# A change to a kernel

A Trainium2 kernel in raw Bass. Each change is traced through the code before it is run; then its result is given, and at the end why.

## The inputs

From the reference program:

~~~python
D_MODEL = 1024
BATCH = 1
SEQ = 512
DEPTH = 2
N_MEM = 256
N_MIXERS = 2
N_A = (DEPTH + 1) // 2
N_B = DEPTH // 2
MIX_WIDTH = D_MODEL
MEM_HEADS = 4
MEM_HEAD_DIM = MIX_WIDTH // 4 // MEM_HEADS
MEM_WIDTH = MEM_HEADS * MEM_HEAD_DIM
MIXER_WIDTH = MIX_WIDTH - MEM_WIDTH
GLA_HEADS = 4
GLA_DV = MIXER_WIDTH // GLA_HEADS
GLA_DK = GLA_DV // 2
GLA_HK = GLA_HEADS * GLA_DK
GLA_GATE_RANK = 16
GLA_GATE_TAU = 16.0
GLA_CHUNK = 64
GLA_IN = 2 * GLA_HK + MIXER_WIDTH + GLA_GATE_RANK + MEM_WIDTH + MIX_WIDTH
DIL_GROUPS = ((128, 1), (512, 4), (2048, 16))
DIL_HEADS = 6
DIL_HEAD_DIM = MIXER_WIDTH // DIL_HEADS
DIL_IN = len(DIL_GROUPS) * 3 * MIXER_WIDTH + MEM_WIDTH + MIX_WIDTH
ROPE_THETA = 500000.0
ROPE_DIM = DIL_HEAD_DIM // 4
NORM_EPS = 1e-6
GRID_W = 64
CTX_LEN = 256
MIX_WIDTH_2 = D_MODEL
NA_HEADS = 6
NA_HEAD_DIM = 64
NA_WIDTH = NA_HEADS * NA_HEAD_DIM
NA_WIN_H = 8
NA_WIN_W = 16
NA_QBLOCK = 16
NA_STRIP = NA_QBLOCK + NA_WIN_W
DIFF_HEADS = 4
DIFF_QK_DIM = 48
def setup_inputs(seed=0):
    out = dict(first_inputs(seed))
    for name, value in second_inputs(seed + 1).items():
        if name != "x":
            out[name + "_2"] = value
    return out
def setup_inputs(seed=0):
    import zlib
    import numpy as np
    out = dict(_drawn_inputs(seed))
    spreads = {}
    factors = {'mem_norm_w': 8.0,
     'norm_w': 2.84,
     'b_gate': 2.716,
     'gla_norm_w': 5.555,
     'na_rpb_2': 8.0,
     'diff_lk2_2': 8.0,
     'conv_b_2': 6.689,
     'conv_ln_b_2': 8.0}
    for name, (base, spread) in spreads.items():
        noise = np.random.default_rng([zlib.crc32(name.encode()), seed]).standard_normal(out[name].shape)
        drawn = base * np.exp(spread * noise) if base else spread * noise
        out[name] = __import__('jax').numpy.asarray(drawn.astype(out[name].dtype))
    for name, factor in factors.items():
        out[name] = (out[name] * factor).astype(out[name].dtype)
    return out
~~~

## The kernel

This version passes the check below. Parts that the changes do not touch are left out, as marked.

~~~python
from contextlib import ExitStack
import itertools
import math
import numpy as np
import concourse.bass as bass
from concourse import mybir
ALU = mybir.AluOpType
ACT = mybir.ActivationFunctionType
F32 = mybir.dt.float32
I32 = mybir.dt.int32
F32R = mybir.dt.float32r
AX_X = mybir.AxisListType.X
AX_XY = mybir.AxisListType.XY
P = 128
D = 1024
KT = D // P
T = 512
TT = T // P
NMEM = 256
CT = NMEM // P
EPS = 1e-6
BANK = 512
BANKS = 8
WCOLS = 512
WSLOTS = 3
WNARROW = 384
MODC = 384
MODS = 3 * D // MODC
GROUP = 32
GROUPS = P // GROUP
UNITS = 4
B_UNITS = 6
MH, MD = 4, 64
GH, GK, GV = 4, 96, 192
GCHUNK = 64
GRANK = 16
GTAU = 16.0
BH, BD = 6, 128
BG = 3
DIL = 4
NH, ND = 6, 64
GRID_W, GRID_H = 64, 8
NQB = 4
STRIP = 32
DH, DD, DV = 4, 48, 96
DPAD = 64
CW = 256
CF = CW // P
TAPS = 31
HALO = TAPS // 2
ROW = T + NMEM + 3 * HALO
KEYS = T + NMEM
NEG = -1e30
C_NK, C_NV, C_DK, C_DV, C_NQ, C_NG, C_DQ, C_DG, C_CA, C_CB, C_CG = (
    0, 384, 768, 1152, 1536, 1920, 2304, 2688, 3072, 3328, 3584)
A_Q, A_K, A_V, A_G, A_M, A_GATE = 0, 384, 768, 1536, 1552, 1808
V_C, V_MEM, V_NORM, V_GPRE, V_GPOST, V_GLA, V_SUB, V_CB, V_LG, V_LB = 0, 16, 24, 40, 56, 72, 75, 81, 85, 89
V_BM = 93
V_EARLY = V_GLA
V_ROWS = V_BM + 2 * 3 * D // P
CW_ROWS = 2 * TAPS
STRIP_START = (0, 8, 24, 32)
BIAS_KIND = (0, 1, 1, 2)
BIAS_OFF = (0, -8, -16)
RPB = NH * 15 * 31
RPB_PAD = 16
# ... lines 67 to 76 left out
    own = np.where(k <= q, 0.0, NEG)
# ... lines 78 to 96 left out
    for kind, block in enumerate((0, 1, 3)):
# ... lines 98 to 103 left out
def schedule():
    s = []
    add = lambda readers, *key: s.append((key, readers))
# ... lines 107 to 161 left out
    def modulation():
        n = next(chunk_no)
        if n:
            l, j = divmod(n - 1, MODS)
            add("v", "modC", l, j)
            if j == MODS - 1:
                add("", "modT", l)
        if n < 2 * MODS:
            add("v", "mod", *divmod(n, MODS))
# ... lines 171 to 194 left out
    for l in range(2):
# ... lines 196 to 202 left out
        else:
            add("v" * 8, "hT", "C1")
            add("aaa", "nk", l)
        add(lat_ctx * 3, "nq", l)
        add("av" * 3, "nvF", l)
# ... lines 208 to 226 left out
        queries = [(lat_ctx, "dF", l, "q", g) for g in range(3)]
        values = [("av", "dF", l, "v", g) for g in range(3)]
        add("v", "nPV", l, NH - 1)
        for p in range(3):
# ... lines 231 to 237 left out
            add(*keys[p])
            add("", "taps", l, "k", p)
            if both:
                for h in before if p else ():
                    add("v", "cPV", l, h)
                for h in pair:
                    add("a", "cT", l, h)
        add(*queries[0])
        add("", "taps", l, "q", 0)
        if both:
            for h in (4, 5):
                add("v", "cPV", l, h)
        add(*queries[1])
        add("v" * (2 + both), "cvT", l)
        add(*queries[2])
        add("aa" * (1 + both), "cvZ", l)
        for g in range(3):
            add(*values[g])
            for t in range(2 * g, 2 * g + 2):
                add("v" if t < TT else "a", "dP", l, "k", t)
                if t:
                    add("a", "dX", l, "k", t - 1)
        first = diff_tiles(l)[0]
        add("v" if first < TT else "a", "dP", l, "q", first)
        add("a", "dX", l, "k", TT + CT - 1)
        for t in range(TT + CT):
            add("av"[t % 2], "dv", l, t)
        add("a", "dX", l, "q", first)
        diff_stage(add, l)
    out, n, split = [], 0, 0
    count = lambda part: sum(split_jobs(key) for key, _ in part)
    wide = [i for i, (key, _) in enumerate(s) if key in (("wout", "A"), ("wout", "B"), ("hcT", 1))]
    bounds = [count(s[:i]) for i in wide] + [count(s)]
    heads = count(s[:[key for key, _ in s].index(("Bproj", 1, 0))])
    for key, readers in s:
        if key == ("Aw", 1):
            out.append((("split", 0), ""))
            split = 1
        units = B_UNITS if heads <= n < bounds[1] else UNITS
        if split_jobs(key) or key in (("hT", "B"), ("hT", "C0"), ("hcT", 1)) or (key[0] == "BS" and key[1] + 1 < BH):
            while split < min(n + units - (key[0] in ("Bproj", "BS") or key == ("hcT", 1)), min(b for b in bounds if b > n)):
                out.append((("split", split), ""))
                split += 1
            n += split_jobs(key)
        out.append((key, readers))
        if key[0] == "Bproj" and key[1] > 0:
            while split < min(n + units - (key[2] > 0), min(b for b in bounds if b > n)):
                out.append((("split", split), ""))
                split += 1
    return out
def split_jobs(key):
    if key[0] in ("nq", "nvF", "Bproj") or key == ("nk", 0) or key == ("nkc", 1):
        return 3
    return {"gate": 1, "dF": 1, "cv": 2, "qm": 2, "Aproj": 2}.get(key[0], 0)
def split_banks(key, n):
    if key[0] == "cv":
        return [(0, 0), (1, 0), (0, 1), (1, 1)][:n]
    groups = split_jobs(key)
    if key[0] == "nk":
        return [(g, 0) for g in range(n)]
    if key[0] == "nkc":
        return [(g, 1) for g in range(n)]
    if key[0] in ("nq", "nvF", "gate", "dF") and n == 2 * groups:
        return [(g, c) for g in range(groups) for c in range(2)]
    return [(g, 0) for g in range(groups)]
def diff_tiles(l):
    return ([TT + t for t in range(CT)] if l == 0 else []) + list(range(TT))
def diff_items(l):
    return [(t, h) for t in diff_tiles(l) for h in range(DH)]
def diff_stage(add, l):
    tiles, items = diff_tiles(l), diff_items(l)
    todo = []
    turns = [(what, t) for t in tiles[1:] for what in ("dP", "dX")]
    def projected(u):
        add("v", "doT", l, u)
        todo.extend((u, half, piece) for half in range(2) for piece in range(2))
    def project():
        u, half, piece = todo.pop(0)
        add("a" if piece else "", "yo", l, u, half, piece)
    for n in range(len(items) + 2):
        for what, t in turns[n:n + 1]:
            add("v" if what == "dP" and t < TT else "a", what, l, "q", t)
        if n >= 2:
            t, h = items[n - 2]
            i = tiles.index(t)
            if h == 1 and i:
                projected(tiles[i - 1])
            add("a", "dT", l, t, h)
        if n < len(items):
            add("aa", "dS", l, *items[n])
        if n >= 2:
            if h == 0 and i:
                add("", "oN", l, tiles[i - 1])
            if h == 1 and i > 1:
                add("", "yx", l, tiles[i - 2])
            if h == 2 and i > 1 and l == 0:
                add("", "nx", tiles[i - 2])
            if todo:
                project()
            add("v" if h == DH - 1 else "", "dPV", l, t, h)
        if n == len(items) and l == 0:
            add("vvvv", "hcT", 1)
    before, last = tiles[-2:]
    project()
    add("", "oN", l, last)
    projected(last)
    add("", "yx", l, before)
    project()
    project()
    if l == 0:
        add("", "nx", before)
    project()
    project()
    add("", "yx", l, last)
    if l == 0:
        add("", "nx", last)
        add("vvv", "nkc", 1)
def fixed_banks(key, i):
    kind = key[0]
    if kind == "dS":
        return (2 * i, 2 * i + 1) if key[2] < TT else (2 * i,)
    if kind == "dT":
        return (4, 5) if key[2] < TT else (4,)
    if kind == "dPV":
        return (6,)
    if kind in ("doT", "yo"):
        return (7,)
    if kind in ("dP", "dX") and key[2] == "q" and key[3] != diff_tiles(key[1])[0]:
        return (7,) if key[1] else (5,) if kind == "dP" else (3,)
    if key == ("hcT", 1):
        return (i,)
    if key == ("nkc", 1):
        return (i,)
    return None
def hybrid_stack_kernel(nc, ins, consts, out):
    steps = schedule()
    base, readers, order_of = {}, [], {}
    for n, (key, who) in enumerate(steps):
        base[key] = len(readers)
        order_of[key] = n
        readers += list(who)
    ordinal, seen = [], {"a": 0, "v": 0}
    for who in readers:
        seen[who] += 1
        ordinal.append(seen[who])
    njobs = {key: len(who) for key, who in steps}
    held, earlier, last_job = [], [], [-1 - i for i in reversed(range(BANKS))]
    for key, who in steps:
        for i in range(len(who)):
            at_ = fixed_banks(key, i) or (min(range(BANKS), key=lambda b: last_job[b]),)
            earlier.append(sorted({last_job[b] for b in at_ if last_job[b] >= 0}))
            for b in at_:
                last_job[b] = len(held)
            held.append(at_)
    mem_scale = MD ** -0.5
    dil_scale = BD ** -0.5
    diff_scale = DD ** -0.5
    lam_init = [0.8 - 0.6 * math.exp(-0.3 * l) for l in range(2)]
    with ExitStack() as ctx:
        def sb(name, shape, dt=F32):
            return ctx.enter_context(nc.sbuf_tensor(name, shape, dt))
        def sem(name):
            return ctx.enter_context(nc.semaphore(name))
        def dram(name, shape):
            return nc.dram_tensor(name, shape, F32, kind="Internal").ap()
        arena_cols = 29696
        with (nc.sbuf_tensor("arena", [P, arena_cols], F32) as arena, nc.sbuf_tensor("hT", [P, KT, T], F32) as hT,
              nc.sbuf_tensor("wring", [P, WSLOTS, KT * WCOLS], F32) as wring,
              nc.sbuf_tensor("branch", [P, KT, T], F32) as branch):
            pass
        arena_r = sb("arena_r", [P, arena_cols], F32R)
        hT_r = sb("hT_r", [P, KT, T], F32R)
        wring_r = sb("wring_r", [P, WSLOTS, KT * WCOLS], F32R)
        branch_r = sb("branch_r", [P, KT, T], F32R)
        def at(off, *dims, parts=P):
            n = math.prod(dims)
            v = arena[0:parts, off:off + n]
            if len(dims) == 1:
                return v
            names = "abcde"[:len(dims)]
            sizes = {c: d for c, d in zip(names[1:], dims[1:])}
            return v.rearrange(f"p ({' '.join(names)}) -> p {' '.join(names)}", **sizes)
# ... lines 420 to 430 left out
        def stats(*dims):
            n = math.prod(dims)
            v = stat[:, cols[0]:cols[0] + n]
            cols[0] += n
            if len(dims) == 1:
                return v
            names = "abcde"[:len(dims)]
            sizes = {c: d for c, d in zip(names[1:], dims[1:])}
            return v.rearrange(f"p ({' '.join(names)}) -> p {' '.join(names)}", **sizes)
# ... lines 440 to 494 left out
        cxcn = at(14336, CT, D)
        fw = at(16384, D)
        nkT = at(10240, 3, T)
        nqT = at(11776, 3, T)
        nqcT = at(13312, 3, NMEM)
        nkcT = at(14336, 3, NMEM)
        vstrip = at(15104, NQB, 2, NH * ND)
        vctx = at(18176, CT, NH * ND)
        bias = at(18944, 2, 3, GRID_H * STRIP)
        dkT = at(13312, DH, T + NMEM)
        dv = at(16384, TT + CT, DH * DV)
        cxn1 = at(22784, TT, D)
        dstage = at(25856, 2, 2 * DH, DPAD)
        dswap = dil_mask[:, :].rearrange("p (h d) -> p h d", d=DD)
        csig = at(25600, T)
        u = at(27008, CF, ROW)
        y = [at(28664, ROW - 2 * HALO), at(26112, ROW - 2 * HALO)]
        nprob = at(0, NQB, BANK)
        nprobT = at(2048, NQB, 4, P)
        vnat = at(2304, TT, NH * ND)
        nvF = [at(0, 3, T), at(1536, 3, NMEM)]
        dF = {"q": [at(0, 3, T), at(3072, 3, NMEM)], "k": [at(1536, 3, T), at(18944, 3, NMEM)],
              "v": [at(10240, 3, T), at(11776, 3, NMEM)]}
        cprob = at(15104, 2, CT, NMEM)
        cprobT = at(16128, 2, CT, NMEM)
        dqT = [at(10240, DH, T), at(12288, DH, NMEM)]
        hflat = hT[:, :, :].rearrange("p k t -> p (k t)")
        dprob = [hflat[:, i * 1536:(i + 1) * 1536].rearrange("p (s k) -> p s k", s=2) for i in range(2)]
        dprob.append(at(18688, 2, T + NMEM))
        dwT = at(20480, 2, TT + CT, P)
        otok = at(22016, 2, DH * DV)
        czn = [at(28664, TT, CW), at(26112, CT, CW)]
        csilu = [at(27008, CF, T), at(28032, CF, NMEM)]
        gmul = at(27008, 2, D)
        ytmp = hflat[:, 3072:4096]
# ... lines 530 to 541 left out
        psum = ctx.enter_context(nc.psum_tensor("psum", [P, BANKS, BANK], F32))
        psum_full = sem("psum_full")
        evac = {"a": sem("evac_scalar"), "v": sem("evac_vector")}
        w_full = [sem(f"w_full{i}") for i in range(WSLOTS)]
        vecs_in, vecs2_in, gla_in, const_in, mem_in, x_in = (sem(n) for n in (
            "vecs_in", "vecs2_in", "gla_in", "const_in", "mem_in", "x_in"))
# ... lines 548 to 562 left out
        fw_in, xc_in, x_final, x_saved, x_back, pads_zero, lam_in, lam_dots, lam_exps, lam_ready = (sem(n) for n in (
            "fw_in", "xc_in", "x_final", "x_saved", "x_back", "pads_zero", "lam_in", "lam_dots", "lam_exps",
            "lam_ready"))
# ... lines 566 to 574 left out
        def bank(key, i):
            return psum[:, held[base[key] + i][0]]
        def claim(pe, key, i):
            for n in earlier[base[key] + i]:
                pe.wait_ge(evac[readers[n]], ordinal[n])
            return bank(key, i)
        def full(eng, key, i):
            eng.wait_ge(psum_full, base[key] + i + 1)
            return bank(key, i)
        def read_by_pe(eng, key):
            eng.wait_ge(psum_full, base[key] + njobs[key])
        def evacuated(eng, key, i=-1):
            n = base[key] + i % njobs[key]
            eng.wait_ge(evac[readers[n]], ordinal[n])
        def cols_of(w, c0, n):
            return w.rearrange("(k p) c -> p k c", p=P)[:, :, c0:c0 + n]
# ... lines 591 to 614 left out
        for l in range(2):
            w2, wo2 = ins["w_in_2"][l], ins["w_out_2"][l]
            for name, c0, n, last in (
                    ("nk", C_NK, 384, ("nk", 1) if l else ("nkc", 0)), ("nq", C_NQ, 384, ("nq", l)), ("nv", C_NV, 384, ("nvF", l)),
                    ("cb", C_CB, 256, ("cv", l, 1)), ("ca", C_CA, 256, ("cv", l, 1)),
                    ("g0", C_NG, 384, ("gate", f"C{l}", 2)), ("g1", C_DG, 384, ("gate", f"C{l}", 5)),
                    ("g2", C_CG, 256, ("gate", f"C{l}", 7)),
                    ("dk", C_DK, 384, ("dF", l, "k", 2)), ("dq", C_DQ, 384, ("dF", l, "q", 2)),
                    ("dv", C_DV, 384, ("dF", l, "v", 2))):
                chunks.append(((name, l), cols_of(w2, c0, n), n, last))
            chunks += [(("yo", l, n), cols_of(wo2, n * 512, 512), 512, ("yo", l, TT - 1, n, 1))
                       for n in range(2)]
        chunk_at = {name: n for n, (name, *_) in enumerate(chunks)}
        def chunk(pe, name):
            n = chunk_at[name]
            pe.wait_ge(w_full[n % WSLOTS], loaded(n))
            return slot(n)
        def loads(n):
            return 3 if chunks[n][0][0] == "Bproj" else 1
        def slot(n):
            c = chunks[n][2]
            return wring[:, n % WSLOTS, 0:KT * c].rearrange("p (k c) -> p k c", c=c)
        def loaded(n):
            return 16 * sum(loads(m) for m in range(n % WSLOTS, n + 1, WSLOTS))
        def slot4(n):
            return wring[:, n % WSLOTS, 0:KT * 384].rearrange("p (k s c) -> p k s c", s=3, c=BD)
        def gate_chunk(ph, i):
            if ph == "A":
                return ("gate", ph, i // 3), (i % 3) * P
            if ph == "B":
                n = (i >= 3) + (i >= 5)
                return ("gate", ph, n), (i - (0, 3, 5)[n]) * P
            return (f"g{i // 3}", int(ph[1])), (i % 3) * P
        split_list = [(key, g) for key, _ in steps for g in range(split_jobs(key))]
        split_at = {job: n for n, job in enumerate(split_list)}
        before_mem = split_at[("Bproj", 1, 0), 0]
        split_starts = [("wout", "A"), ("wout", "B"), ("hcT", 1)]
        split_bounds = [sum(split_jobs(key) for key, _ in steps[:order_of[start]]) for start in split_starts]
        def split_place(n):
            if n < split_bounds[0]:
                return (n + 1) % UNITS
            if n < before_mem:
                return n % UNITS
            if n < split_bounds[1]:
                return (n - before_mem) % B_UNITS
            l = int(n >= split_bounds[2])
            end = (split_bounds[2], len(split_list))[l]
            third, *wide = (chunk_at[name] % WSLOTS for name in (("dv", l), ("yo", l, 0), ("yo", l, 1)))
            if n >= end - 3:
                return (WSLOTS, third, WSLOTS)[n - end + 3]
            if l == 0:
                return n % UNITS
            third, *wide = (chunk_at[name] % WSLOTS for name in (("nk", 1), ("yo", 0, 0), ("yo", 0, 1)))
            return (third, WSLOTS, WSLOTS + 1, *wide)[(n - split_bounds[2]) % (UNITS + 1)]
        def head_split(n):
            return before_mem <= n < split_bounds[1]
        def split_room(n):
            u = split_place(n) - WSLOTS
            if n < split_bounds[0]:
                return 28672
            if n < before_mem:
                return 26112
            if n < split_bounds[1]:
                return (4096, 5120, 13312)[u]
            return 24576 if n < split_bounds[2] else 6144 + KT * P * u
        av_hi = [arena_r[:, off:off + n * c].rearrange("p (k c) -> p k c", c=c)
                 for off, n, c in ((23440, KT, 384), (10240, KT - 1, 384 + GRANK), (26512, 1, 384 + GRANK))]
        def av_parts(i):
            at_ = chunk_at["Av", min(i, 1)]
            c, k = chunks[at_][2], ((0, KT), (0, KT - 1), (KT - 1, KT))[i]
            rest = wring_r[:, at_ % WSLOTS, 0:KT * c].rearrange("p (k c) -> p k c", c=c)
            return at_, slot(at_)[:, k[0]:k[1]], av_hi[i], rest[:, k[0]:k[1]]
        def av_pair(half, k):
            i = 0 if half == 0 else 1 + k // (KT - 1)
            j = k - (KT - 1) * (i == 2)
            _, _, hi, rest = av_parts(i)
            return hi[:, j], rest[:, j]
        wide_keys = [key[1:] for key, _ in steps if key[0] == "wide"]
        out_list = [(*key[1:4], k) for key, _ in steps if key[0] == "outs" for k in key[4]]
        def wide_parts(name, l, n, q):
            at_ = chunk_at[name, l, n]
            room = wide_room[name, l][4 * n + q]
            part = lambda ring: ring[:, at_ % WSLOTS, 2 * q * WCOLS:(2 * q + 2) * WCOLS]
            return at_, part(wring), arena_r[:, room:room + 2 * WCOLS], part(wring_r)
        def wide_hi_count(name, l, n, q):
            return 4 * wide_keys.index((name, l, n)) + q + 1
        def wide_lo_count(name, l, n, q):
            return 2 * wide_keys.index((name, l, n)) + q // 2 + 1
        def out_count(name, l, st, k):
            return out_list.index((name, l, st, k)) + 1
        def last_use(n):
            key, g = split_list[n]
            if key == ("nk", 0) or key == ("nkc", 1):
                key = ("nkc", 0) if key[1] == 0 else ("nk", 1)
            last = max(i for i, (group, _) in enumerate(split_banks(key, njobs[key])) if group == g)
            return base[key] + last + 1
        def split_weights(n):
            key, g = split_list[n]
            kind, l = key[:2]
            if kind == "gate":
# ... lines 715 to 750 left out
        def hi_at(key, k):
            return KT * hi_keys.index(key) + k + 1
# ... lines 753 to 786 left out
        def stage_at(key):
            return stages.index(key)
        def stage_key(n):
            return ("dX", *stages[n][1:])
        def roped_at(key):
            return roped.index(key)
        all_diff = [(l, t, h) for l in range(2) for t, h in diff_items(l)]
        def diff_at(l, t, h):
            return all_diff.index((l, t, h))
        def diff_step(kind, n):
            return (kind, *all_diff[n])
        def diff_tile(l, t):
            return l * (TT + CT) + diff_tiles(l).index(t)
        def o_order(l, t):
            return diff_tile(l, t) + 1
        def halves(t, half):
            if t < TT:
                return psum[:, 2 * half:2 * half + 2, 0:KEYS // 2]
            return psum[:, 2 * half, 0:NMEM]
        def yo_at(l, t):
            return t - TT if t >= TT else CT + t if l == 0 else TT + CT + t
        def ln_pair(l, i):
            return 3 * l + i
        def bprob_tile(g, n):
            if g == 0:
                return bprob[:, P:2 * P] if n == 0 else bprob[:, 2 * n * P:(2 * n + 2) * P]
            return bprob[:, (4 + 4 * g + n) * P:(5 + 4 * g + n) * P]
        def dil_tile(g, n):
            if g == 0:
                return 3 + n // 2, (n % 2) * 2 * P, P if n == 0 else 0
            return 4 + g, n * P, P * g
        def self_bias(pool, l, h):
            if (l, h) == (0, 0):
                pool.wait_ge(const_in, 48)
            pool.wait_ge(bias_in[h % 2], 16 * GRID_H * ((l * NH + h) // 2 + 1))
            v = bias[:, h % 2]
            nc.gpsimd.tensor_tensor(v, v, na_mask[:, :, :], ALU.add).then_inc(bias_ready, 1)
        PT_BANKS = ((0, 4), (4, 3), (7, 4), (11, 4))
        PT_TILES = (1, 2, 3, 4, 5, 6, 7, 8, 9, 10, 11, 12, 13, 14, 15)
        DS_BANK = {0: (0, 0), 1: (1, 0), 2: (0, 1), 3: (1, 1), 4: (3, 0), 5: (2, 0), 6: (3, 1)}
        DS_LAST = (2, 3, 5, 6)
        VECS_IN = 16 * 7
        VECS2_IN = 16 * 21
        X_SAVED = (16, 16 * (1 + TT))
        def mod_key(n):
            return ("mod", *divmod(n, MODS))
        block = ctx.enter_context(nc.Block())
        def sync_items():
            items = []
            for n in range(len(chunks)):
                name = chunks[n][0]
                free = order_of[chunks[n - WSLOTS][3]] if n >= WSLOTS else -1
                if name[:2] == ("wout", "A"):
                    free = order_of[("gate", "A", 7)]
                if name[:2] == ("wout", "B"):
                    free = order_of[("Bproj", BH - 1, BG - 1)]
                if name[0] == "yo":
                    free = max(free, order_of[("dF", name[1], "q", 2)])
                if name == ("nk", 1):
                    free = order_of[("dF", 0, "v", 2)]
                items.append((free, "chunk", n))
            items.append((order_of[("gate", "A", 7)], "x_again", None))
            items.append((order_of[("gate", "B", 7)], "x0_back", None))
            for n in range(2 * MODS):
                items.append((order_of[mod_key(n - 1) if n else ("mPV", "B")], "mod", n))
            for h in range(BH):
                items.append((order_of[mod_key(3 * h)] + 0.5, "stats", h))
            for l in range(2):
                items.append((order_of[("nv", l)], "strips", l))
                for kind in range(3):
                    n = 3 * l + kind
                    items.append((order_of[("BS", n - 1) if n else ("Bproj", 0, 0)], "ebias", (l, kind)))
                for h in range(NH):
                    free = ("wout", "B") if l == 0 else ("yo", 0, TT - 1, 1, 1)
                    items.append((order_of[free if h < 2 else ("nS", l, h - 2)], "bias", (l, h)))
                last_q = ("dP", l, "q", TT - 1)
                items.append((order_of[last_q], "x_back", (l, last_q)))
                items.append((order_of[("dF", l, "v", 2)], "gmul", l))
            return sorted(items, key=lambda i: i[0])
        @block.sync
        def _(sp):
            def late_vectors():
                n_vec = 0
                def piece(r, c, src):
                    sp.dma_start(vrows2[r - V_EARLY:r - V_EARLY + src.shape[0], c:c + src.shape[1]], src).then_inc(vecs2_in, 16)
                    return 1
                gla_w = ins["gla_norm_w"]
                n_vec += piece(V_GLA, 0, gla_w[:, 0:128])
# ... lines 875 to 877 left out
                for l in range(2):
                    sw = ins["diff_subln_g_2"][l:l + 1]
                    for r in range(3):
                        f = r * P
                        while f < (r + 1) * P:
                            e = f % DV
                            n = min(DV - e, (r + 1) * P - f)
                            n_vec += piece(V_SUB + 3 * l + r, f - r * P, sw[:, e:e + n])
                            f += n
# ... lines 887 to 902 left out
            sp.wait_ge(vecs_in, VECS_IN)
            for _, what, arg in sync_items():
                if what == "chunk":
                    name, src, c, last = chunks[arg]
                    if arg >= WSLOTS:
                        last = chunks[arg - WSLOTS][3]
# ... lines 909 to 915 left out
                    for i in range(loads(arg)):
                        dst, part = (slot(arg), src) if loads(arg) == 1 else (slot4(arg)[:, :, i], src[:, :, i])
                        sp.dma_start(dst, part).then_inc(w_full[arg % WSLOTS], 16)
                    if arg == 0:
                        sp.dma_start(x, ins["x"][0].rearrange("(t p) d -> p t d", p=P)).then_inc(x_in, 16)
# ... lines 921 to 997 left out
            def chained(ins):
                count["chain"] += 1
                ins.then_inc(pool_chain, 1)
                pool.wait_ge(pool_chain, count["chain"])
            def root(rs, ss, n, done):
                chained(nc.gpsimd.tensor_scalar(rs, ss, 1.0 / n, EPS, ALU.mult, ALU.add))
                width = rs.shape[1]
                nc.gpsimd.tensor_tensor(rs, rs, minus_half[:, 0:width], ALU.pow).then_inc(done, 1)
            def norm_roots(ph, t):
                _, _, _, ss, rs = norms[ph]
                pool.wait_ge(sq_done, norm_no[ph, t])
                root(rs[:, t:t + 1], ss[:, t:t + 1], D, rstd_ready)
# ... lines 1010 to 1119 left out
        def _(act):
            count = {"chain": 0}
            def chained(ins):
                count["chain"] += 1
                ins.then_inc(act_chain, 1)
                act.wait_ge(act_chain, count["chain"])
            def free(ins):
                ins.then_inc(evac["a"], 1)
            def move(out, in_, scale=1.0):
                return nc.scalar.activation(out, in_, ACT.Copy, scale=scale)
            def square(ph, t):
                src, dst, _, ss, _ = norms[ph]
                if ph == "c1":
                    dst = cxn1
                nc.scalar.activation(dst[:, t], src[:, t], ACT.Square, accum_out=ss[:, t:t + 1]).then_inc(sq_done, 1)
            def rows(r, src, n):
                act.dma_start(vrows[r:r + n, :], src).then_inc(vecs_in, 16)
# ... lines 1137 to 1143 left out
            for key, _ in steps:
# ... lines 1145 to 1157 left out
                elif kind == "split":
                    n = key[1]
                    at_, w, hi, _ = split_weights(n)
                    act.wait_ge(w_full[at_ % WSLOTS], loaded(at_))
                    split_place_free(act, n)
                    move(hi, w).then_inc(split_hi, 1)
                elif kind == "Aw":
                    for i in ((0,), (1, 2))[key[1]]:
                        at_, w, hi, _ = av_parts(i)
                        act.wait_ge(w_full[at_ % WSLOTS], loaded(at_))
                        move(hi, w).then_inc(av_rounded, 1)
                elif kind == "wide":
                    name, l, n = key[1:]
                    read_by_pe(act, ("Ao", GH - 1) if l == "A" else ("BS", BH - 1))
                    for q in range(4):
                        at_, w, hi, _ = wide_parts(name, l, n, q)
                        if q == 0:
                            act.wait_ge(w_full[at_ % WSLOTS], loaded(at_))
                        move(hi, w).then_inc(wide_hi, 1)
                elif kind == "outs":
# ... lines 1178 to 1326 left out
                elif kind == "BPV":
# ... lines 1328 to 1330 left out
                    free(move(bo12.rearrange("p (i b) -> p b i", b=DIL), full(act, key, 1)[:, :].rearrange("p (b i) -> p b i", b=DIL)))
                elif kind == "nk":
                    for j in range(3):
                        free(move(nkT[:, j], full(act, key, j)[:, :]))
# ... lines 1335 to 1338 left out
                elif kind == "dF":
                    l, what, g = key[1:]
                    free(move(dF[what][0][:, g], full(act, key, 0)[:, :]))
                elif kind == "nv":
                    for t in range(TT):
# ... lines 1344 to 1351 left out
                    for st, n in ((0, T), (1, NMEM))[0:njobs[key] // 2]:
                        if st:
                            evacuated(act, key, 1)
                        elif f:
                            evacuated(act, ("cv", key[1], f - 1))
                        free(nc.scalar.activation(csig[:, 0:n], full(act, key, 2 * st)[:, 0:n], ACT.Sigmoid))
                elif kind == "dP":
                    l, what, t = key[1:]
                    if t >= TT:
                        n = stage_at(key)
                        if n >= 2:
                            read_by_pe(act, stage_key(n - 2))
                        free(move(dstage[:, n % 2, :, 0:DD], full(act, key, 0)[:, 0:384].rearrange("p (h d) -> p h d", d=DD)))
                elif kind == "dX":
                    l, what, t = key[1:]
                    dst = dkT[:, :, t * P:(t + 1) * P] if what == "k" else dqT[t // TT][:, :, (t % TT) * P:(t % TT + 1) * P]
                    free(move(dst, full(act, key, 0)[:, :].rearrange("p (h q) -> p h q", q=P)))
                elif kind == "dv" and key[2] % 2 == 0:
                    free(move(dv[:, key[2]], full(act, key, 0)[:, 0:384]))
                elif kind == "nS":
                    l, h = key[1:]
                    act.wait_ge(na_negmax, l * NH + h + 1)
                    for n in range(NQB):
                        nc.scalar.activation(nprob[:, n, 0:256], nprob[:, n, 0:256], ACT.Exp, bias=n_neg[:, n:n + 1],
                                             accum_out=n_s[:, 0, n:n + 1])
# ... lines 1377 to 1448 left out
        def _(dve):
            count = {"chain": 0}
            taps = [0, 0]
            def chained(ins_):
                count["chain"] += 1
                ins_.then_inc(dve_chain, 1)
                dve.wait_ge(dve_chain, count["chain"])
            def free(ins_):
                return ins_.then_inc(evac["v"], 1)
            def mul(out, a, b):
                return nc.vector.tensor_tensor(out, a, b, ALU.mult)
            def scaled(out, a, s):
                return nc.vector.tensor_scalar(out, a, s, None, ALU.mult)
            def norm_scale(ph, t):
                src, dst, _, _, rs = norms[ph]
                dve.wait_ge(rstd_ready, norm_no[ph, t])
                scaled(dst[:, t], src[:, t], rs[:, t:t + 1]).then_inc(xn_ready, 1)
# ... lines 1466 to 1484 left out
            def diff_combine(n):
                l, t, h = all_diff[n]
                evacuated(dve, ("dS", l, t, h))
                rec, s, w = d_rec[:, diff_tile(l, t) % 2, :, h], d_s[:, n % 4], d_w[:, n % 4]
                chained(nc.vector.reciprocal(rec, s))
                chained(nc.vector.scalar_tensor_tensor(w, s[:, 0:1], lam[:, l:l + 1], rec[:, 1:2], ALU.mult, ALU.mult))
                width = KEYS if t < TT else NMEM
                p1, p2 = dprob[n % 3][:, 0, 0:width], dprob[n % 3][:, 1, 0:width]
                nc.vector.scalar_tensor_tensor(p1, p2, w, p1, ALU.mult, ALU.add).then_inc(diff_w, 1)
            for key, _ in steps:
# ... lines 1495 to 1601 left out
                elif kind == "Aproj":
# ... lines 1603 to 1617 left out
                    last = by_chunk(t3)[:, :, GCHUNK - 1:GCHUNK].to_broadcast([GK, T // GCHUNK, GCHUNK])
                    nc.vector.tensor_tensor(by_chunk(t4), last, by_chunk(t3), ALU.subtract).then_inc(gla_cum, 1)
                    dve.wait_ge(gla_exps, 3 * h + 3)
                    nc.vector.tensor_copy(gdec[:, h], by_chunk(t1)[:, :, GCHUNK - 1])
# ... lines 1622 to 1652 left out
                    def mem_normalise(i):
                        evacuated(dve, key, i)
                        chained(nc.vector.reciprocal(m_rec[:, ph, i], m_sum[:, ph, i]))
                        mul(mprob[:, i], mprob[:, i],
                            m_rec[:, ph, i].unsqueeze(2).to_broadcast([P, 2, NMEM])).then_inc(mem_probs, 1)
# ... lines 1658 to 1683 left out
                        free(nc.vector.scalar_tensor_tensor(branch[:, f], full(dve, key, f)[:, :],
                                                            vec[:, V_GLA + f % 3:V_GLA + f % 3 + 1], branch[:, f],
                                                            ALU.mult, ALU.mult))
                elif kind == "wout":
                    ph = key[1]
                    if ph == "A":
                        dve.wait_ge(x_in, 32)
                    if ph == "B":
                        dve.wait_ge(x0_back, 16)
                    if ph == "B":
                        read_by_pe(dve, ("BPV", BH - 1))
                        dve.wait_ge(dil_out, BH)
                        nc.vector.memset(dstage[:, :, :, DD:], 0.0)
                        for t in range(CT):
                            norm_scale("c0", t)
                        dve.wait_ge(fw_in, 16)
                    for t in range(TT):
                        for n in range(2):
                            cut = x[:, t, n * BANK:(n + 1) * BANK]
                            free(nc.vector.tensor_tensor(cut, full(dve, key, 2 * t + n)[:, :], cut, ALU.add))
                        if ph == "B":
                            dve.wait_ge(rstd_ready, norm_no["F", t])
                            nc.vector.scalar_tensor_tensor(x[:, t], x[:, t], norms["F"][4][:, t:t + 1], fw,
                                                           ALU.mult, ALU.mult).then_inc(x_final, 1)
                            norm_scale("C0", t)
                    if ph == "A":
                        for t in range(TT):
                            norm_scale("B", t)
                elif kind == "Bproj":
                    h, g = key[1:]
                    if h >= 2:
                        read_by_pe(dve, ("BS", h - 2))
                    if (h, g) == (0, 0):
                        dve.wait_ge(rope_in, 16)
# ... lines 1718 to 1728 left out
                    else:
                        free(nc.vector.tensor_copy(dst.rearrange("p (b i) -> p b i", b=DIL),
                                                   b[:, :].rearrange("p (i b) -> p b i", b=DIL)))
                elif kind == "BS":
                    h = key[1]
                    p = h % 2
# ... lines 1735 to 1813 left out
                elif kind == "dF":
                    l, what, g = key[1:]
                    if njobs[key] == 2:
                        free(nc.vector.tensor_copy(dF[what][1][:, g], full(dve, key, 1)[:, 0:NMEM]))
                elif kind == "nv":
                    for t in range(CT):
# ... lines 1820 to 1824 left out
                    f = key[2]
                    for st in range(njobs[key] // 2):
                        n, c = ((T, HALO), (NMEM, T + 2 * HALO))[st]
                        evacuated(dve, key, 2 * st)
                        free(mul(u[:, f, c:c + n], full(dve, key, 2 * st + 1)[:, 0:n], csig[:, 0:n]))
                elif kind == "dP":
                    l, what, t = key[1:]
                    if t < TT:
                        n = stage_at(key)
                        if n >= 2:
                            read_by_pe(dve, stage_key(n - 2))
                        b = full(dve, key, 0)[:, 0:384]
                        st = dstage[:, n % 2, :, 0:DD]
                        cos = diff_rope[:, 0, t].unsqueeze(1).to_broadcast([P, 2 * DH, DD])
                        chained(mul(st, b.rearrange("p (h d) -> p h d", d=DD), cos))
                        pairs = b.rearrange("p (h a r d) -> p h a r d", h=2 * DH, a=2, r=2)
                        swap = dswap.rearrange("p h (a r d) -> p h a r d", a=2, r=2)
                        sin = diff_rope[:, 1, t].rearrange("p (a r d) -> p a r d", a=2, r=2)
                        for r in range(2):
                            ins_ = mul(swap[:, :, :, r], pairs[:, :, :, 1 - r],
                                       sin[:, :, r].unsqueeze(1).to_broadcast([P, 2 * DH, 2, DD // 4]))
                        free(ins_)
                        evacuated(dve, key)
                        nc.vector.tensor_tensor(st, st, dswap, ALU.add).then_inc(diff_staged, 1)
                        dve.wait_ge(diff_staged, roped_at(key) + 1)
                elif kind == "dv":
                    if key[2] % 2:
                        free(nc.vector.tensor_copy(dv[:, key[2]], full(dve, key, 0)[:, 0:384]))
                elif kind == "nS":
                    l, h = key[1:]
# ... lines 1855 to 1937 left out
                elif kind == "oN":
# ... lines 1939 to 1941 left out
                    v = otok[:, m % 2].rearrange("p (h d) -> p h d", d=DV)
                    mul(v, v, o_rs[:, t].unsqueeze(2).to_broadcast([P, DH, DV])).then_inc(o_normed, 1)
                elif kind == "doT":
                    l, t = key[1:]
# ... lines 1946 to 1996 left out
        def _(pe):
            def done(ins_):
                ins_.then_inc(psum_full, 1)
            def product(out, pairs):
                pairs = list(pairs)
                for i, (lhsT, rhs) in enumerate(pairs):
                    ins_ = nc.tensor.matmul(out, lhsT, rhs, start=i == 0, stop=i == len(pairs) - 1)
                return ins_
            def features(out, w, c0, m, rhs):
                return product(out, ((w[:, k, c0:c0 + m], rhs[:, k]) for k in range(KT)))
            def split_features(key, i, g, context):
# ... lines 2008 to 2011 left out
                else:
                    pe.wait_ge(split_lo, n + 1 - (split_bounds[1] - before_mem if n >= split_bounds[1] else 0))
                first = key[0] in ("Aproj", "Bproj") or key[1] in ("A", "B")
                x_hi, x_lo, width = (hcT_hi, hcT_lo, NMEM) if context else (hT_hi, hT_lo if first else hT_lo2, T)
# ... lines 2016 to 2024 left out
                done(ins_)
            def split_tokens(out, name, l, t, n, first):
                st, tt = divmod(t, TT)
                hi, lo = out_parts[st]
# ... lines 2029 to 2042 left out
            def tokens(out, lhs, t, w, c0, n):
                return product(out, ((lhs[:, k, t * P:(t + 1) * P], w[:, k, c0:c0 + n]) for k in range(KT)))
            def turn(out, in_):
                n = in_.shape[0]
                return nc.tensor.transpose(out, in_, ident[0:n, 0:n])
            def norm_in(ph):
                pe.wait_ge(xn_ready, norm_pe[ph])
            for key, _ in steps:
# ... lines 2051 to 2270 left out
                elif kind == "BPV":
                    h = key[1]
                    for i in range(4):
                        evacuated(pe, ("BT", h), i)
                    evacuated(pe, ("BS", h), 2)
                    b = claim(pe, key, 0)
                    for n in range(TT):
# ... lines 2278 to 2285 left out
                    done(ins_)
                elif kind in ("nv", "dv", "dP"):
                    l = key[1]
                    if kind == "nv":
                        src, tiles = nvF, [(t, t) for t in range(TT + CT)]
                        evacuated(pe, ("nvF", l), 4)
                        evacuated(pe, ("nvF", l), 5)
                    else:
                        what, t = ("v", key[2]) if kind == "dv" else key[2:]
                        src, tiles = dF[what], [(0, t)]
                        for i in range(njobs["dF", l, what, 2]):
                            evacuated(pe, ("dF", l, what, 2), i)
                    for i, t in tiles:
                        b = claim(pe, key, i)
                        rows, tt = (src[0], t) if t < TT else (src[1], t - TT)
                        for g in range(3):
                            ins_ = turn(b[:, g * P:(g + 1) * P], rows[:, g, tt * P:(tt + 1) * P])
                        done(ins_)
                elif kind == "dX":
                    l, what, t = key[1:]
                    key_p = ("dP", l, what, t)
                    if t < TT:
                        pe.wait_ge(diff_staged, roped_at(key_p) + 1)
                    else:
                        evacuated(pe, key_p)
                    b = claim(pe, key, 0)
                    n = stage_at(key_p)
                    for h in range(DH):
                        ins_ = turn(b[:, h * P:(h + 1) * P], dstage[:, n % 2, 2 * h:2 * h + 2].rearrange("p s d -> p (s d)"))
                    done(ins_)
                elif kind == "nS":
                    l, h = key[1:]
                    lo, j = 64 * (h % 2), h // 2
                    if h == 0:
                        evacuated(pe, ("nk", l))
                        evacuated(pe, ("nkc", l))
                        evacuated(pe, ("nq", l), 4 if l == 0 else 2)
                    k = nkT[lo:lo + ND, j].rearrange("p (r c) -> p r c", c=GRID_W)
                    for n in range(NQB):
                        b = claim(pe, key, n)
                        qn = nqT[lo:lo + ND, j, n * P:(n + 1) * P]
                        product(b[:, 0:256], [(qn, k[:, :, STRIP_START[n]:STRIP_START[n] + STRIP])])
                        done(product(b[:, 256:512], [(qn, nkcT[lo:lo + ND, j])]))
                elif kind == "nT":
                    l, h = key[1:]
                    pe.wait_ge(na_probs, l * NH + h + 1)
                    for n in range(NQB):
                        b = claim(pe, key, n)
                        for k in range(4):
                            ins_ = turn(b[:, k * P:(k + 1) * P], nprob[:, n, k * P:(k + 1) * P])
                        done(ins_)
                elif kind == "nPV":
# ... lines 2338 to 2458 left out
_INS = ['x', 'mem', 'mem_norm_w', 'norm_w', 'w_memkv', 'w_out', 'w_in_a', 'w_gate_up', 'b_gate', 'gla_norm_w', 'w_in_b',
# ... lines 2460 to 2462 left out
def kernel(**inputs):
# ... lines 2464 to 2467 left out
    for name in _INS:
        a = np.ascontiguousarray(inputs[name])
        arrays[f"in_{name}"] = a
        ins[name] = nc.dram_tensor(f"in_{name}", a.shape, mybir.dt.from_np(a.dtype), kind="ExternalInput").ap()
    for name, a in constants().items():
        arrays[f"const_{name}"] = a
        consts[name] = nc.dram_tensor(f"const_{name}", a.shape, mybir.dt.from_np(a.dtype), kind="ExternalInput").ap()
    out = nc.dram_tensor("out", (1, T, D), F32, kind="ExternalOutput").ap()
# ... lines 2476 to 2479 left out
~~~

## The check

Each version is built for the chip and then run in the instruction-level simulator with its race detector on. The run must end, and the outputs must be finite and agree with the reference within bounds. A version can fail by a data race, a semaphore race, a deadlock, NaN or inf, wrong values, a read of memory that it has not written, or a refusal by the build. The simulator fills memory that was never written with NaN and refuses most reads of bytes that still belong to an earlier tile.

## Change 1, to the kernel above

~~~diff
--- before.py
+++ after.py
@@ -247,22 +247,28 @@
         if both:
             for h in (4, 5):
                 add("v", "cPV", l, h)
+        turns = [("k", t) for t in (0, 1, TT, 2, 3, TT + 1)] + [("q", t) for t in diff_tiles(l)]
+        def turn(first, last):
+            for n in range(first, last):
+                if n < len(turns):
+                    what, t = turns[n]
+                    add("v" if t < TT else "a", "dP", l, what, t)
+                if n:
+                    add("a", "dX", l, *turns[n - 1])
         add(*queries[1])
+        turn(0, 3)
         add("v" * (2 + both), "cvT", l)
         add(*queries[2])
+        turn(3, 6)
+        add(*values[0])
         add("aa" * (1 + both), "cvZ", l)
-        for g in range(3):
-            add(*values[g])
-            for t in range(2 * g, 2 * g + 2):
-                add("v" if t < TT else "a", "dP", l, "k", t)
-                if t:
-                    add("a", "dX", l, "k", t - 1)
-        first = diff_tiles(l)[0]
-        add("v" if first < TT else "a", "dP", l, "q", first)
-        add("a", "dX", l, "k", TT + CT - 1)
+        turn(6, 8)
+        add(*values[1])
+        turn(8, 10)
+        add(*values[2])
+        turn(10, len(turns) + 1)
         for t in range(TT + CT):
             add("av"[t % 2], "dv", l, t)
-        add("a", "dX", l, "q", first)
         diff_stage(add, l)
     out, n, split = [], 0, 0
     count = lambda part: sum(split_jobs(key) for key, _ in part)
@@ -275,7 +281,10 @@
             split = 1
         units = B_UNITS if heads <= n < bounds[1] else UNITS
         if split_jobs(key) or key in (("hT", "B"), ("hT", "C0"), ("hcT", 1)) or (key[0] == "BS" and key[1] + 1 < BH):
-            while split < min(n + units - (key[0] in ("Bproj", "BS") or key == ("hcT", 1)), min(b for b in bounds if b > n)):
+            end = min(b for b in bounds if b > n)
+            if n >= bounds[1] and n < end - 2:
+                end -= 1
+            while split < min(n + units - (key[0] in ("Bproj", "BS") or key == ("hcT", 1)), end):
                 out.append((("split", split), ""))
                 split += 1
             n += split_jobs(key)
@@ -307,7 +316,6 @@
 def diff_stage(add, l):
     tiles, items = diff_tiles(l), diff_items(l)
     todo = []
-    turns = [(what, t) for t in tiles[1:] for what in ("dP", "dX")]
     def projected(u):
         add("v", "doT", l, u)
         todo.extend((u, half, piece) for half in range(2) for piece in range(2))
@@ -315,8 +323,6 @@
         u, half, piece = todo.pop(0)
         add("a" if piece else "", "yo", l, u, half, piece)
     for n in range(len(items) + 2):
-        for what, t in turns[n:n + 1]:
-            add("v" if what == "dP" and t < TT else "a", what, l, "q", t)
         if n >= 2:
             t, h = items[n - 2]
             i = tiles.index(t)
@@ -362,8 +368,6 @@
         return (6,)
     if kind in ("doT", "yo"):
         return (7,)
-    if kind in ("dP", "dX") and key[2] == "q" and key[3] != diff_tiles(key[1])[0]:
-        return (7,) if key[1] else (5,) if kind == "dP" else (3,)
     if key == ("hcT", 1):
         return (i,)
     if key == ("nkc", 1):
@@ -504,7 +508,7 @@
         dkT = at(13312, DH, T + NMEM)
         dv = at(16384, TT + CT, DH * DV)
         cxn1 = at(22784, TT, D)
-        dstage = at(25856, 2, 2 * DH, DPAD)
+        dstage = [at(25600, 2 * DH, DPAD), at(17152, 2 * DH, DPAD)]
         dswap = dil_mask[:, :].rearrange("p (h d) -> p h d", d=DD)
         csig = at(25600, T)
         u = at(27008, CF, ROW)
@@ -514,7 +518,7 @@
         vnat = at(2304, TT, NH * ND)
         nvF = [at(0, 3, T), at(1536, 3, NMEM)]
         dF = {"q": [at(0, 3, T), at(3072, 3, NMEM)], "k": [at(1536, 3, T), at(18944, 3, NMEM)],
-              "v": [at(10240, 3, T), at(11776, 3, NMEM)]}
+              "v": [at(1536, 3, T), at(18944, 3, NMEM)]}
         cprob = at(15104, 2, CT, NMEM)
         cprobT = at(16128, 2, CT, NMEM)
         dqT = [at(10240, DH, T), at(12288, DH, NMEM)]
@@ -859,7 +863,7 @@
                 for h in range(NH):
                     free = ("wout", "B") if l == 0 else ("yo", 0, TT - 1, 1, 1)
                     items.append((order_of[free if h < 2 else ("nS", l, h - 2)], "bias", (l, h)))
-                last_q = ("dP", l, "q", TT - 1)
+                last_q = ("dX", l, "q", TT - 1)
                 items.append((order_of[last_q], "x_back", (l, last_q)))
                 items.append((order_of[("dF", l, "v", 2)], "gmul", l))
             return sorted(items, key=lambda i: i[0])
@@ -1361,7 +1365,7 @@
                         n = stage_at(key)
                         if n >= 2:
                             read_by_pe(act, stage_key(n - 2))
-                        free(move(dstage[:, n % 2, :, 0:DD], full(act, key, 0)[:, 0:384].rearrange("p (h d) -> p h d", d=DD)))
+                        free(move(dstage[n % 2][:, :, 0:DD], full(act, key, 0)[:, 0:384].rearrange("p (h d) -> p h d", d=DD)))
                 elif kind == "dX":
                     l, what, t = key[1:]
                     dst = dkT[:, :, t * P:(t + 1) * P] if what == "k" else dqT[t // TT][:, :, (t % TT) * P:(t % TT + 1) * P]
@@ -1693,7 +1697,6 @@
                     if ph == "B":
                         read_by_pe(dve, ("BPV", BH - 1))
                         dve.wait_ge(dil_out, BH)
-                        nc.vector.memset(dstage[:, :, :, DD:], 0.0)
                         for t in range(CT):
                             norm_scale("c0", t)
                         dve.wait_ge(fw_in, 16)
@@ -1834,7 +1837,7 @@
                         if n >= 2:
                             read_by_pe(dve, stage_key(n - 2))
                         b = full(dve, key, 0)[:, 0:384]
-                        st = dstage[:, n % 2, :, 0:DD]
+                        st = dstage[n % 2][:, :, 0:DD]
                         cos = diff_rope[:, 0, t].unsqueeze(1).to_broadcast([P, 2 * DH, DD])
                         chained(mul(st, b.rearrange("p (h d) -> p h d", d=DD), cos))
                         pairs = b.rearrange("p (h a r d) -> p h a r d", h=2 * DH, a=2, r=2)
@@ -2311,7 +2314,7 @@
                     b = claim(pe, key, 0)
                     n = stage_at(key_p)
                     for h in range(DH):
-                        ins_ = turn(b[:, h * P:(h + 1) * P], dstage[:, n % 2, 2 * h:2 * h + 2].rearrange("p s d -> p (s d)"))
+                        ins_ = turn(b[:, h * P:(h + 1) * P], dstage[n % 2][:, 2 * h:2 * h + 2].rearrange("p s d -> p (s d)"))
                     done(ins_)
                 elif kind == "nS":
                     l, h = key[1:]
~~~

### Trace

1. The hunks, in order.
   - Schedule: "dP"/"dX" for keys and queries become `turns`, issued by `turn(first, last)` between `queries`, "cvT", "cvZ" and `values`. All "dv" steps follow the last "dX".
   - Split prefetch: `end -= 1` while `n < end - 2` and `n >= bounds[1]`.
   - `diff_stage`: the interleaved query turns go. `fixed_banks`: query banks 7, 5 and 3 go.
   - `dstage`: one buffer at 25856..26880 becomes two of 512 columns, at 25600..26112 and 17152..17664. Three uses are re-indexed.
   - `dF["v"]`: from 10240/11776 to 1536/18944, the addresses of `dF["k"]`.
   - `last_q` for "x_back": from "dP" to "dX". The pad memset in "wout" B is removed.

2. Turn order, layer 0: `turns` is k0, k1, k4, k2, k3, k5, q4, q5, q0, q1, q2, q3, 12 entries. `turn(0,3)` issues dP k0; dP k1, dX k0; dP k4, dX k1. `turn(3,6)` issues dP k2, dX k4; dP k3, dX k2; dP k5, dX k3. `turn(10,13)` issues dP q2, dX q1; dP q3, dX q2; then dX q3 alone. Layer 1 has 10 entries and its last call is `turn(10,11)`, which issues only dX q3. Each tile is projected and turned once.

3. Can the staging deadlock? dP n waits `read_by_pe(..., stage_key(n - 2))`. dX n-2 is issued in the iteration of dP n-1, so it precedes dP n in every queue. dX n-1 waits `diff_staged` or the evacuation of dP n-1, one step earlier. The definitions of `stages` and `roped` are left out; the rope order k0..k3, q0..q3 is the same as before in any case. No cycle appears.

4. Pads of `dstage`: does "dX" now read unwritten bytes? It transposes `2 * h:2 * h + 2` with 64 columns a head, pads included. Slot 0, 25600..26112, is exactly `csig = at(25600, T)`, which "cv" writes over all T columns. Slot 1 lies in `vstrip`, 15104..18176, consumed by neighbourhood attention. Both are written and finite. Could garbage pads reach the scores? In the old layout `csig` (to 26112) and `y[1]` (26112..26895) already overlay the pads after the memset and before the staging, so the passing version did not keep those pads at zero. The memset was dead for this purpose.

5. Slot 1 against neighbours. `cprobT` ends at 16128 + 1024 = 17152, where the slot begins. The `vstrip` readers are "nPV" matmuls, issued before "dP" on TensorE; the Trainium skill's page "PSUM — Partial Sum Buffer" states that matmuls start and complete in program order, so `full` on a later dP bank covers them. `dv` tiles 2 and 3 (17152..17920) overlay the slot, but they are stored after `full` on a "dv" bank, which follows every "dX". Slot 0 stops at 26112, below `y[1]` and `czn[1]`, and begins at the end of a 1024-column split unit at 24576. These overlays are ordered.

6. `dkT` and `dqT` are written earlier. `dkT`, 13312..16384, overlays `nqcT`, `nkcT` and the context probabilities; "cPV" 4 and 5 are scheduled before `turn(0,3)`. `dqT`, 10240..13312, overlays `nkT` and `nqT`, whose score matmuls are behind. It also covers the old `dF["v"]`, which explains that move.

7. `dF["v"]` over `dF["k"]`: `values[0]` comes after `turn(3,6)`, which issues dP k5, the last reader of the key rows. ScalarE and VectorE store the values after `full` on the dF bank, so the key transposes have completed. The stores are safe on arrival. How long must they live? The reader is kind "dv": `rows, tt = (src[0], t) if t < TT else (src[1], t - TT)`, so the dv 0..3 transposes read 1536..3072 and dv 4, 5 read 18944..19712. All six follow dX q3.

8. Split prefetch near the end: places `end-3` and `end-1` share a unit. With n = end-3 at `values[0]`, the bound is end-1, so split end-1 is held until dF v 1, after dF v 0 is issued. TensorE can reach dF v 0 without that split, so ScalarE's wait for the unit can be met. `split_place_free` is left out.

9. PSUM banks: query dP and dX now take the bank with the smallest `last_job`, and `earlier` is rebuilt from the same list with `claim` waiting on its readers. Reader letters agree with the engine that calls `free`: VectorE for latent dP, ScalarE for context dP and for dX. That closes banks and ordinals.

10. "x_back" then. What does it overwrite? It is queued at `order_of[last_q]` and carries `last_q` as its argument. In the passing version the gate is the last dP of the queries, whose TensorE reads are `dF["q"]` at 0..1536 and, for context, 3072..3840. The gate did not free `dstage`, since the last dX had still to read it. The destination protected is therefore the query rows. `x` is viewed as `x[:, t]` with TT tiles of D, 4096 columns, and the head split units begin at 4096, so `x` fits at 0..4096. Its definition and the DMA lines are left out, so this placement is an inference.

11. Does anything keep that reload off the value rows? With `x` at 0..4096, "x_back" rewrites 1536..3072. Its key is now `("dX", l, "q", TT - 1)`, the step immediately before dv 0. A wait on dX q3, by `psum_full` or by ScalarE's evacuation, says nothing about dv 0..3, which TensorE issues later. Before the change the values lay at 10240 and dv preceded the last dP, so the gate covered everything; now it ends one block too early. Earlier sync-queue items have keys at dF or older steps, none of which names "dv". DMA and TensorE have no common order without a semaphore, here needed from the dv transposes to the reload.

12. Context values at 18944 overlap `dprob[2]` and `bias`. `dprob` is filled after "dS", which follows dv on TensorE. The layer-1 bias load is keyed after the last layer-0 "yo". Both close. "gmul" at 27008 keeps its dF v 2 key, and "cvZ" still precedes it in the steps; its waits are left out.

13. Weighing: staging, pads, banks and splits close on printed lines. The remaining fault is the reload of `x` against the dv transposes reading `dF["v"][0]`, in both layers and not dependent on timing, given the inferred address of `x`. A race detector should report it before wrong values can show. A hidden extra wait on the sync queue, or another home for `x`, is the way this would pass.

Verdict before the run: it fails with a data race (chance of passing: 25 in 100).

### Result

The version failed with a data race.

~~~text
RaceCondition: Single-core race (core 0)
WRITE(arena) without proper synchronization with prior op READ(arena) which is PE instruction #5367, but this WRITE is only synchronized with PE instructions through #5366. The current op is SDMA packets on HWDGE queue of SP (qSPDynamicHW) engines 0,1,2,3,4,5,6,7,8,9,10,11,12,13,14,15 (#337 on engine 0).
Prior Instruction I-12716 :  PE Matmult wait:S[evac_scalar]>=247 out=[dt.float32@psum_set+3072:[[4096, 128], [1, 128]]] in=[dt.float32@ident_set:[[128, 128], [1, 128]], dt.float32@arena_set+1536:[[29696, 128], [1, 128]]] start_tensor_calc=True stop_tensor_calc=True is_transpose=True tile_size=(128, 128) tile_position=(0, 0) 
Current Instruction I-498 :  SP DMACopy wait:S[x_saved]>=16 out=[dt.float32@arena_set:[[29696, 128], [1024, 4], [1, 1024]]] in=[dt.float32@x_dram_set:[[1024, 128], [131072, 4], [1, 1024]]] queue=qSPDynamicHW mode=Copy oob_is_err=True cce_op=AluOpType.bypass single_packet=False ant_dge_precooked=True  update:S[x_back]+=16
~~~

## Trying a fix

Steps 10 and 11 found this. The SP DMACopy I-498, writing 4096 columns from `arena_set` offset 0, is ordered only through PE #5366; #5367 is I-12716, a transpose reading offset 1536, where `dF["v"][0]` lies. `last_q` must name the last latent "dv" step, in both layers.

~~~diff
--- before.py
+++ after.py
@@ -864,5 +864,5 @@
                     free = ("wout", "B") if l == 0 else ("yo", 0, TT - 1, 1, 1)
                     items.append((order_of[free if h < 2 else ("nS", l, h - 2)], "bias", (l, h)))
-                last_q = ("dX", l, "q", TT - 1)
+                last_q = ("dv", l, TT - 1)
                 items.append((order_of[last_q], "x_back", (l, last_q)))
                 items.append((order_of[("dF", l, "v", 2)], "gmul", l))
~~~

The new key moves both the queue place and, likely, the wait of the reload behind dv 3, TensorE's last read below column 4096; dv 4 and 5 read at 18944. A second fault may be hidden in layer 1: split end-3 seems to share its unit with end-4, while `turn(0, 3)` adds five bank claims before the last query product. ScalarE could then wait for TensorE and TensorE for ScalarE. That keeps the chance moderate. Chance of passing: 52 in 100.

The patched version deadlocked.

~~~text
DeadlockException: Deadlock detected!
simulate(): machine quiescent with 34 timeline(s) still parked — deadlock:
  core 0 I-1124: parked on SemWait { wait: SyncWait { sync_type: semaphore, id: 127, ant_name: Some("split_hi"), wait_mode: sem_ge_imm, wait_value: Some(140), wait_reg: None }, receive_overhead_ns: 35 }
  core 0 I-1126: parked on DeviceAcquire { device: Engine { engine: Pool, component: WAIT_STAGE }, role: OTHER, parts: DeviceParts { mask: 65535, mode: 0 } }
  core 0 I-1128: parked on DeviceAcquire { device: Engine { engine: Pool, component: WAIT_STAGE }, role: OTHER, parts: DeviceParts { mask: 65535, mode: 0 } }
  core 0 I-1130: parked on DeviceAcquire { device: Engine { engine: Pool, component: WAIT_STAGE }, role: OTHER, parts: DeviceParts { mask: 65535, mode: 0 } }
[cut]
~~~

### A second try, on top of the first

The first fault is gone; another that it hid now shows. The cut message has Pool's I-1124 waiting for `split_hi` 140, so split 139 is missing, likely end-3 of 142. Layer 1 likely has 30 splits (3+3+3+4+8+9), so end-4 takes place 26 % 5 = 1, `WSLOTS`, as does end-3. Split end-3 is issued before `dF q 0` and likely waits for `dF q 2` on TensorE. `turn(0, 3)` puts five jobs between them: with q 0, q 1 and two "cvT" jobs that makes nine, so the ninth claims the bank of q 0, whose evacuation ScalarE has queued behind the split. A repair must issue end-3 no earlier than q 2; there every older evacuation precedes it. The prefetch bound does this without moving the turns.

~~~diff
--- before.py
+++ after.py
@@ -284,5 +284,5 @@
             end = min(b for b in bounds if b > n)
             if n >= bounds[1] and n < end - 2:
-                end -= 1
+                end -= 3 if n < end - 4 else 1
             while split < min(n + units - (key[0] in ("Bproj", "BS") or key == ("hcT", 1)), end):
                 out.append((("split", split), ""))
~~~

Splits end-3 and end-2 now come just before `dF q 2`, when TensorE can reach that product without a later ScalarE step; end-1 stays at v 1. No split is skipped, since each still precedes its job. Layer 0 is trimmed alike, which only delays splits. The risk lies in left-out waits of Pool and VectorE, and in layer 1 after this point, which no run has yet reached. The matching count 140 supports the diagnosis. Chance of passing: 77 in 100.

The patched version passed the check.

The pass, not repeated on a chip, bears out both repairs together; the prefetch bound was not run alone. The split count and ScalarE's wait rest on left-out lines. The patch cures both faults. Against "A repair must issue end-3 no earlier than q 2": another unit in `split_place` for end-3 might break the circle too. The bound also trims layer 0, giving up lookahead where no deadlock was shown.

## Why change 1 failed

Two rules decide the case.

The first is that a reload needs a wait that covers the last engine instruction that reads the bytes it overwrites. A wait on one TensorE instruction covers the earlier ones, since matmuls complete in program order, but no later one. Before the change the values lay at 10240, outside the reload, and the "dv" steps had no need of this gate. A chip would be harmed: the reload can replace value rows before they are transposed.

The second is that an engine may wait only for work that can finish without that engine's later instructions. ScalarE runs its steps in order. Before the change only q 0, q 1 and the two "cvT" jobs of layer 1 stood before q 2, fewer than `BANKS`, so q 2 needed no bank that ScalarE had still to free. The early split then did no harm. The same circular wait would hang a chip, given the left-out wait for the shared unit.

The trace in hindsight. Steps 7 and 11 decided the data race. Step 10 placed `x` at 0..4096 by inference, and the message confirms it.

Step 8 weighed the unit that end-3 shares with end-1, but not the one that end-3 likely shares with end-4 in layer 1. Step 3 looked for a cycle in the staging alone, and step 9 checked the banks without the splits queued on ScalarE. So step 13's claim that the banks and splits close on printed lines did not hold: the first try's run deadlocked.

The patched version keeps the new `dstage` slots, the missing pad memset and the free bank choice, which supports steps 4, 5 and 9 on those points in the simulator.

To carry over. When a change moves a buffer under a later DMA reload, or moves its readers in the order, check that the reload's gate covers the last reader of the bytes it overwrites. When it puts more PSUM jobs between a prefetch and the use that the prefetch waits for, count them against the banks: a claim may need an evacuation queued behind that prefetch.
